# A change to a kernel

A Trainium2 kernel in Tile. Each change is traced through the code before it is run; then its result is given, and at the end why.

## The inputs

From the reference program:

~~~python
D_MODEL = 2048
BATCH = 1
SEQ = 512
DEPTH = 1
D_MIX = D_MODEL
HG_DK = 128
HG_DV = 128
HG_WIDTH = D_MIX // 2
HG_HEADS = HG_WIDTH // HG_DV
HG_QK = HG_HEADS * HG_DK
GDN_DK = 128
GDN_DV = 128
GDN_WIDTH = D_MIX - HG_WIDTH
GDN_HEADS = GDN_WIDTH // GDN_DV
GDN_QK = GDN_HEADS * GDN_DK
CONV_K = 4
CHUNK = 64
D_FF = 4 * D_MODEL
N_MOD = 6
EPS = 1e-6
HG_COLS = 2 * HG_QK + 2 * HG_WIDTH
GDN_CONV_CH = 2 * GDN_QK + GDN_WIDTH
GDN_COLS = GDN_CONV_CH + GDN_WIDTH + 2 * GDN_HEADS
IN_COLS = HG_COLS + GDN_COLS
kernel_name = "hybrid_hgrn2_gdn_parallel_heads_adaln"
_drawn_inputs = setup_inputs
def setup_inputs(seed: int = 0) -> dict:
    key = jax.random.key(seed)
    ks = jax.random.split(key, 20)
    f32 = jnp.float32
    nrm = lambda k, s, sc: jax.random.normal(k, s, f32) * sc
    gain = lambda k, s: 1.0 + 0.05 * jax.random.normal(k, s, f32)
    dtv = jnp.exp(jax.random.uniform(ks[13], (DEPTH, GDN_HEADS), f32, np.log(1e-3), np.log(1e-1)))
    return {
        "x": nrm(ks[0], (BATCH, SEQ, D_MODEL), 1.0),
        "c": nrm(ks[1], (BATCH, D_MODEL), 1.0),
        "w_ada": nrm(ks[2], (DEPTH, D_MODEL, N_MOD * D_MODEL), 0.5 * D_MODEL ** -0.5),
        "b_ada": nrm(ks[3], (DEPTH, N_MOD * D_MODEL), 0.02),
        "pre_mix_norm": gain(ks[4], (DEPTH, D_MODEL)),
        "post_mix_norm": gain(ks[5], (DEPTH, D_MODEL)),
        "pre_ffn_norm": gain(ks[6], (DEPTH, D_MODEL)),
        "post_ffn_norm": gain(ks[7], (DEPTH, D_MODEL)),
        "w_in": nrm(ks[8], (DEPTH, D_MODEL, IN_COLS), D_MODEL ** -0.5),
        "hg_lb_logits": nrm(ks[9], (DEPTH + 1, HG_HEADS, HG_DK), 0.5),
        "hg_norm": gain(ks[10], (DEPTH, HG_DV)),
        "gdn_conv_w": nrm(ks[11], (DEPTH, CONV_K, GDN_CONV_CH), CONV_K ** -0.5),
        "gdn_a_log": jnp.log(jax.random.uniform(ks[12], (DEPTH, GDN_HEADS), f32, 1.0, 16.0)),
        "gdn_dt_bias": dtv + jnp.log(-jnp.expm1(-dtv)),
        "gdn_norm": gain(ks[14], (DEPTH, GDN_DV)),
        "w_out": nrm(ks[15], (DEPTH, D_MIX, D_MODEL), D_MIX ** -0.5),
        "w_ff1": nrm(ks[16], (DEPTH, D_MODEL, D_FF), D_MODEL ** -0.5),
        "w_ff2": nrm(ks[17], (DEPTH, D_FF, D_MODEL), D_FF ** -0.5),
    }
def setup_inputs(seed=0):
    import zlib
    import numpy as np
    out = dict(_drawn_inputs(seed))
    spreads = {}
    factors = {'post_mix_norm': 3.543,
     'pre_ffn_norm': 3.63,
     'post_ffn_norm': 3.941,
     'hg_norm': 4.553,
     'gdn_norm': 5.726}
    for name, (base, spread) in spreads.items():
        noise = np.random.default_rng([zlib.crc32(name.encode()), seed]).standard_normal(out[name].shape)
        drawn = base * np.exp(spread * noise) if base else spread * noise
        out[name] = __import__('jax').numpy.asarray(drawn.astype(out[name].dtype))
    for name, factor in factors.items():
        out[name] = (out[name] * factor).astype(out[name].dtype)
    return out
~~~

## The kernel

This version passes the check below. Parts that the changes do not touch are left out, as marked.

~~~python
from contextlib import ExitStack
import concourse.bass as bass
import concourse.tile as tile
from concourse import mybir
from concourse._compat import with_exitstack
from concourse.masks import make_identity
F32 = mybir.dt.float32
F32R = mybir.dt.float32r
I16 = mybir.dt.int16
BF16 = mybir.dt.bfloat16
AF = mybir.ActivationFunctionType
ALU = mybir.AluOpType
P = 128
NADA = 2
ADV = 0.17
LP0 = 7
LP1 = 23
LP2 = 3
LATE = 20
AHEAD = 7
X_IN = 3.0
X_AT = 4
W_AT2 = 8
W_AT = 4
NLAST = 5
SLACK = 1.57
SLACK1 = 1.0
NV = 1
PJ = 3
LOOK = 6
T = 512
D = 2048
KT = D // P
NCH = T // P
NH = 8
DFF = 8192
EPS = 1e-6
GDN0 = 4096
C_HQ, C_HF, C_HI, C_HG = 0, 1024, 2048, 3072
C_GQ, C_GK, C_GV, C_GG, C_AB = 4096, 5120, 6144, 7168, 8192
# ... lines 41 to 43 left out
START_BLOCKS = G0 + H0 + G1 + H1
CUTS = [(0, 2, 0, 16), (2, 2, 0, 16), (4, 2, 0, 8), (6, 2, 0, 8), (4, 4, 8, 16),
        (8, 4, 0, 8), (12, 4, 0, 8), (8, 4, 8, 16), (12, 4, 8, 16)]
START_UNITS = [(k0, nk, START_BLOCKS[i : i + 8 // nk])
               for k0, nk, lo, hi in CUTS for i in range(lo, hi, 8 // nk)]
IN1_COLS = [cc + h * P for h in range(2, NH) for cc in (C_GK, C_GQ, C_GV, C_HF, C_HQ, C_HI, C_GG, C_HG)]
GROUPS = [(0,), (1,)] + [(k, k + 1) for k in range(2, KT, 2)]
SLOTS = [(g, j) for g, kts in enumerate(GROUPS) for j in range(4 * len(kts))]
ADA_REST = (4, 3, 2, 5)
# ... lines 53 to 83 left out
ORDER = (1, 2, 5, 6, 3, 7, 4)
# ... lines 85 to 103 left out
def first_sums(key, t, quarter):
    c, d, e, f = ((key, q, t) for q in ("11", "22", "12", "n"))
    return ([(c, quarter("11", t)), (d, quarter("22", t)), (e, quarter("12", t))],
            [("pool", e, d, e), ("pool", f, c, e)])
# ... lines 108 to 110 left out
        after = jobs[s + 1] if s + 1 < len(jobs) else None
# ... lines 112 to 122 left out
class WeightStream:
    def __init__(self, nc, pool, plan, load_ahead, split_ahead, bufs):
        self.nc, self.pool, self.plan = nc, pool, plan
        self.la, self.sa, self.bufs = load_ahead, split_ahead, bufs
        self.on_get = None
        self.on_load = None
        self.alt = None
        self.pool_l = ()
        self.nl = self.ns = self.ng = 0
        self.raw, self.hl = {}, {}
# ... lines 133 to 164 left out
    def _free(self):
        return self._tag() is not None
    def _load(self):
# ... lines 168 to 174 left out
        if hasattr(pool, "tile"):
            raw = pool.tile([P, 1024], F32, tag=tag, name=f"raw{i}", bufs=nb)
# ... lines 177 to 183 left out
    def _pair(self, i):
        kind = self.pairs.pop(0)
        self.pairs.append(kind)
        if kind is None:
            return (self.pool.tile([P, 1024], F32R, tag="wh", name=f"wh{i}", bufs=self.bufs[1]),
                    self.pool.tile([P, 1024], F32R, tag="wl", name=f"wl{i}", bufs=self.bufs[2]))
        if kind == "2":
            return (self.wide.tile([P, 1024], F32R, tag="wh2", name=f"wh{i}", bufs=1),
                    self.wide.tile([P, 1024], F32R, tag="wl2", name=f"wl{i}", bufs=1))
        w = self.wide.tile([P, 2048], F32R, tag=kind, name=f"w{i}", bufs=1)
        return w[:, :1024], w[:, 1024:]
    def _split(self):
# ... lines 196 to 203 left out
        if not step and len(e) > 2:
            if isinstance(self.alt, list):
                h, lo = self.alt.pop(0)
            else:
                h, lo = (self.alt.tile([P, 1024], F32R, tag=t, name=f"{t}{i}", bufs=e[2]) for t in ("wh", "wl"))
# ... lines 209 to 262 left out
):
    nc = tc.nc
    PSUM = bass.MemoryType.PSUM
# ... lines 266 to 269 left out
    const = ctx.enter_context(tc.tile_pool(name="const", bufs=1))
    big = ctx.enter_context(tc.tile_pool(name="big", bufs=1))
    wpool = ctx.enter_context(tc.tile_pool(name="wpool", bufs=2))
    dram = ctx.enter_context(tc.tile_pool(name="dram", bufs=1, space=bass.MemoryType.DRAM))
    def wrow(W, r, nb):
        return W[r // 256 * 4 + nb], 2
    start_blocks, start_units = START_BLOCKS, START_UNITS
    NB_FF = DFF // P
    RB = 4
    NR = NB_FF // RB
# ... lines 280 to 282 left out
    for i, col in enumerate(IN1_COLS):
        for hf in range(2):
            plan.append((("in1", col, hf), (Wi[len(start_units) + 2 * i + hf], 8)))
    OUT_PAIRS = [8, 0, 10, 2, 12, 4, 14, 6]
    SLOT = dict(zip([r + i for r in OUT_PAIRS for i in (0, 1)], [i for i in range(16) if i % 4] + [0, 4, 8, 12]))
    for nbs in ((0,), (0, 1), (2,), (3,)):
        for i, r in enumerate(OUT_PAIRS):
            for nb in nbs:
                e = (("out", r, nb), wrow(w_out, r * P, nb))
                other = (nb == 3 and i >= 8 - NLAST) or (nb == 0 and len(nbs) == 2 and i > 0)
                plan.append(e + (NLAST,) if other else e)
    for a in range(2):
# ... lines 295 to 297 left out
    def f1_quarter(r):
        return lambda q, t: w_ff1[2 * (RB * r + t + 2 * (int(q[1]) - 1)) + int(q[0]) - 1]
    def f2_quarter(rs, m):
        return lambda q, t: wrow(w_ff2, rs[t] * RB * P + (int(q[0]) - 1) * 256, m + 2 * (int(q[1]) - 1))[0]
    CHUNKS = [(r, r + 1) for r in range(0, NR, 2)]
    for r in range(1, NR):
# ... lines 304 to 310 left out
    psx = ctx.enter_context(tc.tile_pool(name="psx", bufs=1, space=PSUM))
    def bank(tag, name):
        return psx.tile([P, T], F32, tag=tag, name=name, bufs={"pj": PJ, "wg": 5 - PJ}.get(tag, 1))
    clock = [0.0]
    def mm(ps, lhsT, rhs, start=True, stop=True, cost=None, chain=False):
        nc.tensor.matmul(ps, lhsT=lhsT, rhs=rhs, start=start, stop=stop, skip_group_check=chain)
        n = 1
        for k in rhs.shape[1:]:
            n *= k
        if rhs.dtype == F32R:
            clock[0] += max(n, 256) / 512 * 0.2135
        else:
            m = lhsT.shape[1]
            clock[0] += max(n, m) / 512 * 0.87 if cost is None else cost
    def tp(ps, in_):
        nc.tensor.transpose(out=ps, in_=in_, identity=ident)
        clock[0] += 0.107
# ... lines 328 to 330 left out
    ident = const.tile([P, P], F32, name="ident")
    make_identity(nc, ident)
    ones = const.tile([P, P], F32, name="ones")
    nc.gpsimd.memset(ones, 1.0)
    onesr = const.tile([P, P], F32R, name="onesr")
    nc.gpsimd.tensor_copy(out=onesr, in_=ones)
    mhalf = const.tile([P, 16], F32, name="mhalf")
    nc.gpsimd.memset(mhalf, -0.5)
    triu = const.tile([P, P], F32, name="triu")
# ... lines 340 to 342 left out
    stril = const.tile([P, P], BF16, name="stril")
    blk16 = const.tile([P, P], BF16, name="blk16")
    blk16r = const.tile([P, P], F32R, name="blk16r")
    im16 = const.tile([P, 16], F32, name="im16")
    lmask = [const.tile([P, 64], BF16, name=f"lmask{l}") for l in range(6)]
    ident64 = const.tile([P, 64], BF16, name="ident64")
    blk64 = const.tile([P, 64], BF16, name="blk64")
# ... lines 350 to 378 left out
    hH = big.tile([P, KT, T], F32R, tag="hH", name="hH")
    hL = big.tile([P, KT, T], F32R, tag="hL", name="hL")
    vecT = const.tile([P, 114], F32, name="vecT")
    convT = const.tile([P, 96], F32, name="convT")
    c2 = const.tile([P, KT], F32, name="c2")
    sc1 = const.tile([P, KT], F32, name="sc1")
    shm = const.tile([P, KT], F32, name="shm")
    sc1f = const.tile([P, KT], F32, name="sc1f")
    shf = const.tile([P, KT], F32, name="shf")
    hga = const.tile([P, NH], F32, name="hga")
    hgan = const.tile([P, NH], F32, name="hgan")
    hgb = const.tile([P, NH], F32, name="hgb")
    hgb1 = const.tile([P, NH], F32, name="hgb1")
    nwh = const.tile([P, 2], F32, name="nwh")
    la = const.tile([P, NCH, NH], F32, name="la")
    beta = const.tile([P, NCH, NH], F32, name="beta")
    gcum = const.tile([P, NCH, NH], F32, name="gcum")
    eg = const.tile([P, NCH, NH], F32, name="eg")
    ekt = const.tile([P, NCH, NH], F32, name="ekt")
    tl = const.tile([P, NCH, NH], F32, name="tl")
    fold = const.tile([32, 16], F32, name="fold")
    def rsqrt_to(dst, src, scale, eps):
        n = src.shape[1]
        nc.vector.tensor_scalar(out=dst, in0=src, scalar1=scale, scalar2=eps, op0=ALU.mult, op1=ALU.add)
        nc.gpsimd.tensor_tensor(out=dst, in0=dst, in1=mhalf[:, :n], op=ALU.pow)
    def ada_load(alloc, seg, cb, r):
        a = alloc(f"ada{seg}_{cb}_{r}")
        nc.sync.dma_start(out=a, in_=w_ada[2 * len(SLOTS) + (ADA_REST.index(seg) * 4 + cb) * KT + r])
        return a
    def ada_vector(a, ncol, r0, nr, acc, first):
        for r in range(nr):
            av, cv = a[:, r * ncol : (r + 1) * ncol], c2[:, r0 + r : r0 + r + 1]
            if first and r == 0:
                nc.vector.tensor_scalar(out=acc, in0=av, scalar1=cv, scalar2=None, op0=ALU.mult)
            else:
                nc.vector.scalar_tensor_tensor(out=acc, in0=av, scalar=cv, in1=acc, op0=ALU.mult, op1=ALU.add)
    def ada_pool(a, ncol, r0, nr, acc, first, behind=None):
        if behind is not None:
            with tc.issue_after(behind):
                return ada_pool(a, ncol, r0, nr, acc, first)
        dst = acc if first else a
        for r in range(nr):
            s = slice(r * ncol, (r + 1) * ncol)
            nc.scalar.activation(out=dst[:, s], in_=a[:, s], func=AF.Copy, scale=c2[:, r0 + r : r0 + r + 1])
        if not first:
            nc.gpsimd.tensor_tensor(out=acc, in0=a, in1=acc, op=ALU.add)
    def column_sum(ps, i, a, w, start=True, stop=True):
        for g in range(2):
            s = slice(64 * g, 64 * (g + 1))
            mm(ps[s, i, : w.shape[1]], a[:, s], w, start, stop, cost=0.08)
    def total_of(ps, a, aH, aL):
        nc.scalar.copy(out=aH, in_=a)
        nc.vector.tensor_tensor(out=aL, in0=a, in1=aH.bitcast(F32), op=ALU.subtract)
        mm(ps, onesr, aH, True, False)
        mm(ps, onesr, aL, False, True)
    def mm3(ps, aH, aL, bH, bL, start, stop, chain=False):
        mm(ps, aH, bH, start, False, chain=chain)
        mm(ps, aH, bL, False, False, chain=chain)
        mm(ps, aL, bH, False, stop, chain=chain)
    partst = ExitStack()
    part_pool = partst.enter_context(tc.tile_pool(name="part", bufs=1))
    ada_pool_ = partst.enter_context(tc.tile_pool(name="adap", bufs=1))
    mixAst = ExitStack()
    mixA = mixAst.enter_context(tc.tile_pool(name="mixA", bufs=1))
    mixst = ExitStack()
    MIXA = ("up", "z", "th", "kT", "qT", "vT", "gate", "KS", "QP", "hf", "qs", "hv", "hgate")
    pools = {}
    def mt(tag, name, bufs=1, shape=(P, T), dt=F32):
        pool = mixA if tag in MIXA else pools["mix"]
        return pool.tile(list(shape), dt, tag=tag, name=name, bufs=bufs)
    heads = {}
    def conv_silu(u, blk, tag, name, bufs):
        up = mt("up", f"up{name}", 1, (P, T + 3))
        nc.gpsimd.memset(up[:, :3], 0.0)
        nc.scalar.copy(out=up[:, 3:], in_=u)
        z = mt("z", f"z{name}")
        nc.scalar.activation(out=z, in_=u, func=AF.Copy, scale=convT[:, 72 + blk : 73 + blk])
# ... lines 456 to 464 left out
    def gate_of(u, name, tag):
        th = mt("th", f"gth{name}")
        nc.scalar.activation(out=th, in_=u, func=AF.Tanh, scale=0.5)
        g = mt(tag, name)
        nc.vector.scalar_tensor_tensor(out=g, in0=th, scalar=1.0, in1=u, op0=ALU.add, op1=ALU.mult)
        return g
    def gpre(kind, h, u):
        d = heads.setdefault(("g", h), {})
        if kind == C_GK:
            d["k"] = conv_silu(u, 8 + h, "kT", f"kT{h}", 2)
            tokens.add(("gk", h))
        elif kind == C_GQ:
            d["q"] = conv_silu(u, h, "qT", f"qT{h}", 2)
        elif kind == C_GV:
            d["v"] = conv_silu(u, 16 + h, "vT", f"vT{h}", 1)
        else:
            d["g"] = gate_of(u, f"ggate{h}", "gate")
    def hpre(kind, h, u):
# ... lines 483 to 492 left out
        elif kind == C_HQ:
            d["qs"] = mt("qs", f"qs{h}")
            nc.scalar.copy(out=d["qs"], in_=u)
            d["QP"] = mt("QP", f"QP{h}")
            nc.vector.tensor_tensor(out=d["QP"], in0=u, in1=d["f"], op=ALU.mult)
            tokens.add(("hq", h))
        elif kind == C_HI:
            d["v"] = mt("hv", f"hvT{h}")
            nc.scalar.copy(out=d["v"], in_=u)
        else:
            d["g"] = gate_of(u, f"hgate{h}", "hgate")
    partial = {}
    startst = ExitStack()
    sp = startst.enter_context(tc.tile_pool(name="start", bufs=1))
    pools["mix"] = sp
    def sm(name):
        return bank("wh", name)
    craw = sp.tile([P, KT], F32, name="craw")
    nc.sync.dma_start(out=craw, in_=c[0].rearrange("(p r) -> p r", p=P))
    cth = sp.tile([P, KT], F32, name="cth")
    nc.scalar.activation(out=cth, in_=craw, func=AF.Tanh, scale=0.5)
    nc.vector.scalar_tensor_tensor(out=c2, in0=cth, scalar=1.0, in1=craw, op0=ALU.add, op1=ALU.mult)
    nc.vector.tensor_scalar(out=c2, in0=c2, scalar1=0.5, scalar2=None, op0=ALU.mult)
    oT = big.tile([P, 16, T], F32, tag="y", name="xo")
# ... lines 517 to 528 left out
    alog = sp.tile([P, NH], F32, name="alog")
    dtb = sp.tile([P, NH], F32, name="dtb")
    def late_loads():
        nc.sync.dma_start(out=cvr, in_=gdn_conv_w[0].rearrange("j (b n) -> (j b) n", n=P))
        nc.sync.dma_start(out=abraw, in_=Wab.rearrange("p (k n) -> p k n", n=16))
        nc.sync.dma_start(out=alog, in_=gdn_a_log[0].partition_broadcast(P))
        nc.sync.dma_start(out=dtb, in_=gdn_dt_bias[0].partition_broadcast(P))
    def late_consts():
        pv = sm("pv2")
        nc.tensor.transpose(out=pv[:, :96], in_=cvr, identity=ident[:96, :96])
        nc.scalar.copy(out=convT, in_=pv[:, :96])
    pv = sm("pv")
    nc.tensor.transpose(out=pv[:, :114], in_=vec, identity=ident[:114, :114])
    nc.scalar.copy(out=vecT, in_=pv[:, :114])
    b_shm, b_scm, b_shf, b_scf = (vecT[:, i * 16 : (i + 1) * 16] for i in range(4))
    w_pm, w_pf = vecT[:, 64:80], vecT[:, 80:96]
# ... lines 545 to 548 left out
    mx = sp.tile([P, NH], F32, name="mx")
    e0 = sp.tile([P, 2, NH], F32, name="e0")
    nc.vector.tensor_tensor(out=mx, in0=l0, in1=l1, op=ALU.max)
    nc.vector.tensor_tensor(out=e0[:, 0, :], in0=l0, in1=mx, op=ALU.subtract)
    nc.vector.tensor_tensor(out=e0[:, 1, :], in0=l1, in1=mx, op=ALU.subtract)
    nc.scalar.activation(out=e0, in_=e0, func=AF.Exp)
    nc.vector.tensor_tensor(out=mx, in0=e0[:, 0, :], in1=e0[:, 1, :], op=ALU.add)
# ... lines 556 to 561 left out
    ssx2 = sp.tile([P, 2, 4], F32, name="ssx2")
    ssx = sp.tile([P, 4], F32, name="ssx")
    junk = sp.tile([P, 1024], BF16, name="junkx")
    rstd = sp.tile([P, 4], F32, name="rstdx")
    stage = sp.tile([P, 4, T], F32, name="stage")
    R1 = sp.tile([P, T], F32, name="R1")
    xn = [xn4[:, tok, :] for tok in range(4)]
    early = {}
    def x_thread():
# ... lines 571 to 573 left out
        def spread(tok, dg):
            ts = slice(tok * P, (tok + 1) * P)
            mm(pr[:, ts], ones, dg)
            nc.vector.tensor_copy(out=R1[:, ts], in_=pr[:, ts])
        for tok in range(4):
            for hf in range(2):
# ... lines 580 to 582 left out
                nc.scalar.activation(out=junk, in_=xn4[:, tok, hf * 1024 : (hf + 1) * 1024], func=AF.Square,
                                     accum_out=ssx2[:, hf, tok : tok + 1])
                if hf == 0 and tok > 0:
                    spread(tok - 1, dg)
            nc.vector.tensor_tensor(out=ssx[:, tok : tok + 1], in0=ssx2[:, 0, tok : tok + 1],
                                    in1=ssx2[:, 1, tok : tok + 1], op=ALU.add)
            rsqrt_to(rstd[:, tok : tok + 1], ssx[:, tok : tok + 1], 1.0 / D, EPS)
            dg = sp.tile([P, P], F32, tag="dgx", bufs=2, name=f"dgx{tok}")
# ... lines 591 to 597 left out
    for i, bl in enumerate(start_blocks):
# ... lines 599 to 605 left out
        else:
            partial[bl] = part_pool.tile([P, T], F32, tag="part", bufs=6, name=f"part{nm}")
    npp = [0]
    after_get = []
    def src0(*bl):
        return partial[bl] if bl in partial else accs[bl]
# ... lines 612 to 626 left out
        for cb, bl in enumerate(bls):
# ... lines 628 to 651 left out
    gd = dram.tile([NCH * NH, P], F32, name="gd")
    def decay_terms():
# ... lines 654 to 663 left out
        nc.scalar.copy(out=abT, in_=pab[:32, :])
# ... lines 665 to 669 left out
        ab = sp.tile([P, NCH, 16], F32, name="ab")
        nc.vector.tensor_copy(out=ab, in_=pf[:, :64].rearrange("p (c n) -> p c n", c=NCH))
        yy = sp.tile([P, NCH, NH], F32, name="yy")
        ee = sp.tile([P, NCH, NH], F32, name="ee")
# ... lines 674 to 694 left out
        gT = sp.tile([32, P], F32, name="gT")
# ... lines 696 to 701 left out
    STAGE = ["up", "z", "th", "kT", "qT", "kT", "qT", "vT", "gate", "KS", "QP", "hf", "qs", "hv"]
# ... lines 703 to 705 left out
    def on_load(us):
        dma[0] = max(dma[0], clock[0]) + us
    def ada_slot(i):
        g, j = SLOTS[i]
        t = []
        for k in range(2):
            n = (2 * i + k) % (len(STAGE) + NADA)
            name = f"adas{g}_{j}_{k}"
            if n < NADA:
                a = sp.tile([P, 512], F32, tag="adas", bufs=NADA, name=name)
# ... lines 716 to 723 left out
    def ada_thread():
        nl = 0
        for i, (g, j) in enumerate(SLOTS):
# ... lines 727 to 748 left out
            if j == 0:
                sums[g] = [sp.tile([P, n], F32, tag=f"asum{n}", name=f"asum{n}_{g}", bufs=2)
# ... lines 751 to 758 left out
    def x_transposes(ps, kt):
        for tok in range(4):
            tp(ps[:, tok * P : (tok + 1) * P], xn[tok][:, kt * P : (kt + 1) * P])
# ... lines 762 to 809 left out
    def run(recs, fill, wait, slack):
        recs = [[t, 0.0, None] for t in recs]
        while recs or (fill is not None and not wait):
            for t in recs:
                if t[2] is not None and t[2] in tokens:
# ... lines 815 to 836 left out
    def pj(name):
        return bank("pj", name)
    def pw(name, tag="wg"):
        return bank(tag, name).rearrange("p (c n) -> p c n", c=NCH)
    def pwh(name):
        return pw(name, "wh")
    def pq(name, tag="sg"):
        return bank(tag, name)[:, :P]
    def bc(v, n=P):
        return v.unsqueeze(2).broadcast_to([P, NCH, n])
    def halves(ps, lhsT, rhs, gs=(0, 1)):
        for ch in range(NCH):
            for g in gs:
                s = slice(64 * g, 64 * (g + 1))
                mm(ps[s, ch, :64], lhsT(s, ch), rhs(s, ch), cost=0.11 if g == 0 else 0.055)
    def bm(m, n=P):
        return m.unsqueeze(1).broadcast_to([P, NCH, n])
    def c3(t):
        return t.rearrange("p (c n) -> p c n", c=NCH)
    def project(col, out):
        ps = pj(f"pj{col}")
        for hf in range(2):
            wH, wL = ws.get(("in1", col, hf))
            for kk in range(8):
                kt = hf * 8 + kk
                mm3(ps, wH[:, kk, :], wL[:, kk, :], hH[:, kt, :], hL[:, kt, :], kt == 0, kt == KT - 1)
                yield 0
        out.append(ps)
# ... lines 865 to 880 left out
    def gdn_decay(h):
        E = mt("E", f"E{h}", 1, (P, NCH, P))
        nc.sync.dma_start(out=E, in_=gd.rearrange("(c h) n -> h c n", h=NH)[h].partition_broadcast(P))
        heads.setdefault(("g", h), {})["E"] = E
    def gdn_solve(h):
# ... lines 886 to 927 left out
        for x, n, i0 in (("X1", 16, 0), ("X2", 8, 8)):
            XH = mt(x, f"{x}H{h}", 1, (P, NCH, n, 8), F32R)
            XL = mt("ya" if n == 16 else "Ud", f"{x}L{h}", 1, (P, NCH, n, 8), F32R)
# ... lines 931 to 959 left out
    def gdn_rec(h):
# ... lines 961 to 981 left out
        def values():
            pv = pw(f"pvv{h}")
            for ch in range(NCH):
                tp(pv[:, ch, :], vT[:, ch * P : (ch + 1) * P])
            vb = mt("vb", f"vb{h}", 1, (P, NCH, P))
            nc.vector.tensor_tensor(out=vb, in0=pv, in1=bc(rb), op=ALU.mult)
            tokens.add(("v", h))
            d["vb"] = vb
        def queries():
            ssq = mt("ssq", f"ssq{h}", 1, (P, NCH))
            pqq = pw(f"pqq{h}")
            for ch in range(NCH):
                tp(pqq[:, ch, :], qT[:, ch * P : (ch + 1) * P])
            for ch in range(NCH):
                nc.scalar.activation(out=junk, in_=pqq[:, ch, :], func=AF.Square, accum_out=ssq[:, ch : ch + 1])
            rqs = mt("rqs", f"rqs{h}", 1, (P, NCH))
            rsqrt_to(rqs, ssq, 1.0, 4 * EPS)
            nc.vector.tensor_scalar(out=rqs, in0=rqs, scalar1=P ** -0.5, scalar2=None, op0=ALU.mult)
            d["rqs"] = rqs
        for l, extra in ((4, values), (5, queries)):
            py = pw(f"py{h}_{l}")
            halves(py, lambda s, ch: Ap[s, ch, s], lambda s, ch: Ud[s, ch, :])
            Y = mt("ya", f"Y{h}_{l}", 1, (P, NCH, P))[:, :, :64]
# ... lines 1005 to 1018 left out
        U = mt("U", f"U{h}", 1, (P, NCH, P))
        nc.gpsimd.memset(U[64:, :, :64], 0.0)
        nc.scalar.copy(out=U[:64, :, :64], in_=Ud[:64])
        nc.scalar.copy(out=U[64:, :, 64:], in_=Ud[64:])
        py = pw(f"py{h}_6")
        for ch in range(NCH):
            mm(py[:64, ch, :64], Ap[64:, ch, :64], Ud[64:, ch, :])
        Y = mt("ya", f"Y{h}_6", 1, (P, NCH, P))[:, :, :64]
# ... lines 1027 to 1035 left out
        S = None
        for ch in range(NCH):
            cs = slice(ch * P, (ch + 1) * P)
            if ch == 0:
                R = vb[:, 0, :]
            else:
                p1 = pq(f"p1_{h}_{ch}")
                mm(p1, kT[:, cs], S)
                R = mt("R", f"R{h}_{ch}", 2, (P, P))
# ... lines 1045 to 1049 left out
            vn = mt("vn", f"vn{h}_{ch}", 2, (P, P))
            nc.scalar.copy(out=vn, in_=p2)
            yield 1.5
            if ch < NCH - 1:
# ... lines 1054 to 1063 left out
            if ch > 0:
                mm(po[:, 1, :], qT[:, cs], S)
            if ch < NCH - 1:
                S = Sn
# ... lines 1068 to 1075 left out
    def gdn_fin(h):
        yield "gate_g", h
        d = heads.pop(("g", h))
        yield from finish_head(f"g{h}", 8 + h, d["osb"], d["sso"], nwh[:, 1:2], d["g"], d["rqs"])
        tokens.add(("gfin", h))
    def hg_rec(h):
# ... lines 1082 to 1085 left out
        pd = pwh(f"pd{h}")
        halves(pd, lambda s, ch: KS[:, ch * P + s.start : ch * P + s.stop],
               lambda s, ch: qs[:, ch * P + s.start : ch * P + s.stop])
        nc.vector.tensor_tensor(out=hd, in0=pd[:, :, :64], in1=bm(ident64, 64), op=ALU.mult)
        nc.gpsimd.memset(at[64:, :, :64], 0.0)
        yield 0.8
        tot = f
        for l in range(7):
# ... lines 1094 to 1096 left out
            if l < 6:
                halves(pa, lambda s, ch: KS[:, ch * P + s.start : ch * P + s.stop],
                       lambda s, ch: QP[:, ch * P + s.start : ch * P + s.stop])
                nc.vector.copy_predicated(out=hd, mask=bm(lmask[l].bitcast(I16), 64), data=pa[:, :, :64])
            else:
                for ch in range(NCH):
                    mm(pa[:64, ch, :64], KS[:, ch * P : ch * P + 64], QP[:, ch * P + 64 : (ch + 1) * P])
                nc.scalar.copy(out=at[:64, :, 64:], in_=pa[:64, :, :64])
                nc.scalar.copy(out=at[:64, :, :64], in_=hd[:64])
                nc.scalar.copy(out=at[64:, :, 64:], in_=hd[64:])
            tv = tot[:, : 2 * nb].rearrange("p (n two) -> p n two", two=2)
            q4 = QP.rearrange("p (n two b) -> p n two b", two=2, b=b)
# ... lines 1109 to 1120 left out
        vk = mt("hvk", f"hvk{h}", 1, (P, NCH, P))
        nc.scalar.copy(out=vk, in_=pv)
        tokens.add(("hv", h))
        yield 1.56
# ... lines 1125 to 1127 left out
        kk = mt("hkk", f"hk{h}", 1, (P, NCH, P))
        nc.scalar.copy(out=kk[:, : NCH - 1], in_=pk[:, : NCH - 1])
        yield 1.5
        osb = at
        sso = mt("hsso", f"hsso{h}", 1, (P, NCH))
        junk = mt("hjunk", f"hjunk{h}", 1, (P, P), BF16)
        S = None
        for ch in range(NCH):
            cs = slice(ch * P, (ch + 1) * P)
            if ch < NCH - 1:
                p4 = pq(f"hp4_{h}_{ch}", "sh")
# ... lines 1139 to 1147 left out
            if ch > 0:
                mm(po, QP[:, cs], S, False, True)
            if ch < NCH - 1:
                S = Sn
# ... lines 1152 to 1156 left out
    def hg_fin(h):
        yield "gate_h", h
        d = heads.pop(("h", h))
        yield from finish_head(f"h{h}", h, d["osb"], d["sso"], nwh[:, 0:1], d["g"])
        tokens.add(("hfin", h))
    gacc = []
    def ada_tile(name):
        return part_pool.tile([P, T], F32, tag="part", bufs=6, name=name)
    def ada_chunks():
        for seg in (4, 3, 2):
            for cb in range(4):
                for r in range(KT):
                    yield seg, cb, r
    def ada_rest():
        todo = list(ada_chunks())
        tiles = {}
        accs_ = {}
        late = []
        def finish(seg, cb, acc):
            if seg == 2:
                bgt = ada_tile(f"bgt{cb}")[0:1, :]
                nc.sync.dma_start(out=bgt, in_=b_ada[:, 2 * D + cb * 512 : 2 * D + (cb + 1) * 512])
                nc.gpsimd.tensor_tensor(out=acc[0:1, :], in0=acc[0:1, :], in1=bgt, op=ALU.add)
                gacc.append(acc)
                return
            dst, bias = (sc1f, b_scf) if seg == 4 else (shf, b_shf)
            pc = bank("sh", f"pca{seg}_{cb}").rearrange("p (k n) -> p k n", n=64)
            for k in range(4):
                column_sum(pc, k, acc[:, k * P : (k + 1) * P], ones[:, :64])
            ks = slice(4 * cb, 4 * cb + 4)
            nc.vector.tensor_tensor(out=dst[:, ks], in0=pc[:, 0:4, 0], in1=bias[:, ks], op=ALU.add)
            if seg == 4:
                nc.vector.tensor_tensor(out=dst[:, ks], in0=dst[:, ks], in1=w_pf[:, ks], op=ALU.mult)
        for i, (seg, cb, r) in enumerate(todo):
            for s2, c2_, r2 in todo[i : i + LOOK]:
                if (s2, c2_, r2) not in tiles:
                    if r2 == 0:
                        accs_[(s2, c2_)] = ada_tile(f"aacc{s2}_{c2_}")
                    tiles[(s2, c2_, r2)] = ada_load(
                        lambda n: ada_pool_.tile([P, T], F32, tag="ada", bufs=LOOK + 1, name=n),
                        s2, c2_, r2)
            acc = accs_[(seg, cb)]
            ada_pool(tiles.pop((seg, cb, r)), 512, r, 1, acc, r == 0, ws.cast)
            if late and i >= late[0][0]:
                finish(*late.pop(0)[1:])
            if r == KT - 1:
                late.append((i + 5, seg, cb, acc))
            yield
        for e in late:
            finish(*e[1:])
    gfd = dram.tile([1, D], F32, name="gfd")
    mids = []
    def ada_gtf():
        seq = [(cb, r) for cb in range(4) for r in range(KT)]
        queue, late, acc = [], [], None
        def finish(cb, acc):
            cs = slice(cb * 512, (cb + 1) * 512)
            wp = ada_tile(f"wpostf{cb}")
            nc.sync.dma_start(out=wp[0:1, :], in_=post_ffn_norm[0:1, cs])
            ps = bank("wg", f"pgf{cb}")
            gsplit = mids[0].tile([P, 2, T], F32R, tag="xr", bufs=3, name=f"gsplit{cb}")
            total_of(ps, acc, gsplit[:, 0, :], gsplit[:, 1, :])
            nc.vector.tensor_tensor(out=wp[0:1, :], in0=ps[0:1, :], in1=wp[0:1, :], op=ALU.mult)
            nc.sync.dma_start(out=gfd[0:1, cs], in_=wp[0:1, :])
        for i in range(len(seq) + LOOK):
            if i < len(seq):
                queue.append(ada_load(lambda n: ada_pool_.tile([P, T], F32, tag="ada", bufs=LOOK + 1, name=n),
                                      5, *seq[i]))
            if i >= LOOK:
                cb, r = seq[i - LOOK]
                if r == 0:
                    acc = ada_tile(f"aaccf{cb}")
                ada_pool(queue.pop(0), 512, r, 1, acc, r == 0, ws.cast)
                if r == KT - 1:
                    bgt = ada_tile(f"bgf{cb}")[0:1, :]
                    nc.sync.dma_start(out=bgt, in_=b_ada[:, 5 * D + cb * 512 : 5 * D + (cb + 1) * 512])
                    nc.gpsimd.tensor_tensor(out=acc[0:1, :], in0=acc[0:1, :], in1=bgt, op=ALU.add)
                    late.append((i + 4, cb, acc))
            if late and i >= late[0][0]:
                finish(*late.pop(0)[1:])
            yield
        for e in late:
            finish(*e[1:])
    gsteps = ada_gtf()
    steps = ada_rest()
    pace = {"on": False, "n": 0, "done": 0}
    total = sum(1 for e in plan if e[0][0] == "in1") - 12
    def on_get():
        if not pace["on"]:
            return
        pace["n"] += 1
        while pace["done"] * total < pace["n"] * 192:
            pace["done"] += 1
            next(steps, None)
    ws.on_get = on_get
    def gdn_thread():
        for h in range(NH):
            yield "solve", h
            yield "gpre", h
            yield 1.27 * (h == 0)
            yield from gdn_rec(h)
            yield from gdn_fin(h)
    def solve_thread():
        for h in range(NH):
            if h > 0:
                yield "levels", h - 1
            gdn_decay(h)
            yield "gk", h
            yield "started", 0
            yield 3.45
            yield from gdn_solve(h)
    def hg_thread():
        for h in range(NH):
            yield "hq", h
            yield "hpre", h
            yield 3.0
            yield from hg_rec(h)
            yield from hg_fin(h)
    def out_mm(ps, w, r, tok, start, stop):
        ts = slice(tok * P, (tok + 1) * P)
        for i in range(2):
            mm3(ps, oH[:, SLOT[r + i], ts], oL[:, SLOT[r + i], ts], w[0][:, i, :], w[1][:, i, :],
                start and i == 0, stop and i == 1)
    def finish(bls):
        for bl in sorted(bls, key=lambda b: b[2] != C_GG and b[2] in (C_GQ, C_GV)):
            u = src0(*bl)
            if bl[1] == 0:
                (hpre if bl[0] == "h" else gpre)(bl[2], 0, u)
        for key, tok in (((*G0[2],), ("gpre", 0)), ((*G0[3],), ("gate_g", 0)), ((*H0[1],), ("started", 0)),
                         ((*H0[2],), ("hpre", 0)), ((*H0[3],), ("gate_h", 0))):
            if key in bls:
                tokens.add(tok)
    def fill_thread():
        for i, (k0, nk, bls) in enumerate(start_units):
            yield from start_unit(i)
            if k0 + nk < KT:
                continue
            after_get.append(lambda bls=bls: finish(bls))
        while after_get:
            after_get.pop(0)()
        pending = []
        def flush(n):
            while True:
                for p in [p for p in pending if p[0] is None or p[0] in tokens]:
                    pending.remove(p)
                    p[1](*p[2:5])
                    if p[5] is not None:
                        tokens.add(p[5])
                held = [p for p in pending if p[6]]
                if len(held) <= n:
                    return
                yield held[0][0]
# ... lines 1309 to 1316 left out
        for h in range(2, NH):
# ... lines 1318 to 1322 left out
            for need, f, cc, tok in todo:
                yield from flush(PJ - 1)
                out = []
                yield from project(cc + h * P, out)
                pending.append((need, f, cc, h, out.pop(), tok, True))
        yield from flush(0)
        assert not pending
        for _ in steps:
            pass
        ws.on_get = None
        for cb in range(4):
            cs = slice(cb * 512, (cb + 1) * 512)
            wp = ada_tile(f"wpost{cb}")
            nc.sync.dma_start(out=wp, in_=post_mix_norm[0, cs].partition_broadcast(P))
            ps = pj(f"pgw{cb}")
            mm(ps, ones, gacc[cb])
            nc.vector.tensor_tensor(out=gacc[cb], in0=ps, in1=wp, op=ALU.mult)
        def on_get():
            for _ in range(2):
                next(gsteps, None)
        ws.on_get = on_get
        ps3 = [pj(f"pout0_{tok}") for tok in range(3)]
        for i, r in enumerate(OUT_PAIRS):
            for j in (r, r + 1):
                yield ("gfin", j - 8) if r >= 8 else ("hfin", j)
                sl = SLOT[j]
                nc.scalar.copy(out=oH[:, sl, :], in_=oT[:, sl, :])
                nc.vector.tensor_tensor(out=oL[:, sl, :], in0=oT[:, sl, :], in1=oH[:, sl, :].bitcast(F32),
                                        op=ALU.subtract)
            w = ws.get(("out", r, 0))
            for tok in range(3):
# ... lines 1354 to 1356 left out
    after = []
    oH = big.tile([P, 16, T], F32R, tag="hH", name="oH")
    oL = big.tile([P, 16, T], F32R, tag="hL", name="oL")
    ET = mybir.EngineType
# ... lines 1361 to 1366 left out
    pools["mix"] = mixst.enter_context(tc.tile_pool(name="mix", bufs=1))
# ... lines 1368 to 1371 left out
    x2d = dram.tile([T, D], F32, name="x2d")
    gd = [dram.tile([7, P, 2, T], F32, name=f"gd{r}") for r in range(NR)]
    with ExitStack() as st:
        mp = st.enter_context(tc.tile_pool(name="mid", bufs=1))
        ws.alt = mp
        mids.append(mp)
        z = big.tile([P, 4, D], F32, tag="y", name="z")
        ssy = mp.tile([P, 4, 4], F32, name="ssy")
        ssm = mp.tile([P, 2, 4], F32, name="ssm")
        rsm = mp.tile([P, 2, 4], F32, name="rsm")
        junk = mp.tile([P, 1024], BF16, name="junkm")
        def scaled(ps, tok, nb):
            nc.scalar.activation(out=junk[:, :512], in_=ps, func=AF.Square, accum_out=ssy[:, tok, nb : nb + 1])
            nc.vector.tensor_tensor(out=z[:, tok, nb * 512 : (nb + 1) * 512], in0=ps, in1=gacc[nb], op=ALU.mult)
        def post_norm(tok):
            nc.vector.tensor_reduce(out=ssm[:, 0, tok : tok + 1], in_=ssy[:, tok, :],
                                    axis=mybir.AxisListType.X, op=ALU.add)
            rsqrt_to(rsm[:, 0, tok : tok + 1], ssm[:, 0, tok : tok + 1], 1.0 / D, EPS)
        def residual(tok):
            for hf in range(2):
                xr = mp.tile([P, 1024], F32, tag="xr", bufs=3, name=f"xr{tok}_{hf}")
                cs = slice(hf * 1024, (hf + 1) * 1024)
                nc.sync.dma_start(out=xr, in_=xf[tok * P : (tok + 1) * P, cs])
                nc.vector.scalar_tensor_tensor(out=z[:, tok, cs], in0=z[:, tok, cs], scalar=rsm[:, 0, tok : tok + 1],
                                               in1=xr, op0=ALU.mult, op1=ALU.add)
                nc.scalar.activation(out=junk, in_=z[:, tok, cs], func=AF.Square,
                                     accum_out=ssy[:, tok, hf : hf + 1])
            nc.vector.tensor_tensor(out=ssm[:, 1, tok : tok + 1], in0=ssy[:, tok, 0:1], in1=ssy[:, tok, 1:2],
                                    op=ALU.add)
            rsqrt_to(rsm[:, 1, tok : tok + 1], ssm[:, 1, tok : tok + 1], 1.0 / D, EPS)
        def pre_norm(tok):
            dg = mp.tile([P, P], F32, tag="dg", name=f"dg{tok}", bufs=2)
            nc.vector.tensor_scalar(out=dg, in0=ident, scalar1=rsm[:, 1, tok : tok + 1], scalar2=None, op0=ALU.mult)
            if tok == 0:
                after.append(bank("wh", "pr"))
            nc.tensor.matmul(after[1][:, tok * P : (tok + 1) * P], lhsT=ones, rhs=dg, start=True, stop=True)
            nc.sync.dma_start(out=x2d[tok * P : (tok + 1) * P, :], in_=z[:, tok, :])
# ... lines 1409 to 1442 left out
    with ExitStack() as st:
        fp = st.enter_context(tc.tile_pool(name="ff", bufs=1))
        def stage(name, shape=(P, 1024)):
            return fp.tile(list(shape), F32, tag="st", bufs=2, name=name)
        R = fp.tile([P, T], F32, tag="wl2", bufs=1, name="R")
        nc.vector.tensor_copy(out=R, in_=after[1])
        hs = [fp.tile([P, 1024], F32, tag=t, bufs=nb, name=f"hs{t}{i}") for t, nb in (("rc", 4), ("raw2", 3), ("wh2", 1))
              for i in range(nb)]
        PLACE = {1: 0, 2: 1, 4: 2, 3: 3}
        def xbuf(i, q, name):
            return fp.tile([P, 2048], F32R, tag=f"x{i}{q}", bufs=1, name=name)
        x50 = xbuf(5, 0, "wa")
        ws.alt = [(x50[:, :1024], x50[:, 1024:])]
        for kt in range(KT):
# ... lines 1457 to 1460 left out
            if kt == 0:
                hA = big.tile([P, 4, 8, 256], F32R, tag="hH", name="hA")
                hB = big.tile([P, 4, 8, 256], F32R, tag="hL", name="hB")
# ... lines 1464 to 1473 left out
        Y = big.tile([P, 8192], F32, tag="y", name="Y")
        y2 = Y.rearrange("p (t n) -> p t n", t=4)
        nx, ny, nz = [0], [0], [0]
        def xbank(name):
            nx[0] += 1
            return bank(("pj", "pj", "pj", "wh")[(nx[0] - 1) % 4], name)
        def ybank(name):
            return bank("wg", name)
        def zbank(name):
            nz[0] += 1
            return bank(("sg", "sh")[nz[0] % 2], name)
        Yv = Y.rearrange("p (s j n) -> p s j n", s=16, j=2)
        S = Yv[:, 8:12]
        def gslots(r):
            return Yv[:, r % 2 * 4 : r % 2 * 4 + 4]
        def squared(v):
            nc.scalar.activation(out=v, in_=v, func=AF.Square)
        def g_sums(r):
            G = gslots(r)
            nc.vector.tensor_tensor(out=S[:, 0], in0=G[:, 3], in1=G[:, 0], op=ALU.subtract)
            nc.vector.scalar_tensor_tensor(out=S[:, 1], in0=S[:, 0], scalar=-1.0, in1=G[:, 1],
                                           op0=ALU.mult, op1=ALU.subtract)
            nc.vector.tensor_tensor(out=S[:, 2], in0=G[:, 1], in1=G[:, 0], op=ALU.subtract)
            nc.vector.scalar_tensor_tensor(out=S[:, 3], in0=S[:, 1], scalar=-1.0, in1=G[:, 2],
                                           op0=ALU.mult, op1=ALU.subtract)
        def split_to(src, H, L):
            nc.scalar.copy(out=H.bitcast(F32R), in_=src)
            nc.vector.tensor_tensor(out=L.bitcast(F32R), in0=src, in1=H, op=ALU.subtract)
        parts = {}
        def g_split(r, grp):
            G = gslots(r)
# ... lines 1505 to 1515 left out
            H, L = (Yv[:, 12:15], G[:, 1:4]) if r < NR - 1 else (Yv[:, 1:4], Yv[:, 12:15])
# ... lines 1517 to 1519 left out
        def g_store(r, grp):
            for i0, i1, h, v in parts.pop((r, grp)):
                nc.sync.dma_start(out=gd[r][i0:i1, :, h, :].rearrange("s p n -> p s n"),
                                  in_=v.rearrange("p s j n -> p s (j n)"))
        A = {}
        def h_sums():
# ... lines 1526 to 1530 left out
            for kp in range(4):
# ... lines 1532 to 1540 left out
                for i, src, eng in ((5, s1[:, 0], nc.vector), (6, s1[:, 1], nc.vector), (7, s2[:, 0], nc.gpsimd),
                                    (3, s2[:, 1], nc.gpsimd)):
                    H, L = A[i]
# ... lines 1544 to 1546 left out
        def ff1_plain():
            pss_ = [xbank(f"pf0_{j}") for j in range(RB)]
            halves_ = h_sums()
            def part(j, a, w, k):
                q = slice(1, 3) if a else slice(0, 4, 3)
                mm3(pss_[j].rearrange("p (t n) -> p t n", t=2), w[0][:, k, :], w[1][:, k, :], hA[:, q, k, :],
                    hB[:, q, k, :], a == 0 and k == 0, a == 1 and k == 7)
# ... lines 1554 to 1568 left out
            G = gslots(0)
# ... lines 1570 to 1579 left out
        def ff1(r):
            G = gslots(r)
            xs = [xbank(f"px{r}_{u}") for u in range(2)]
            ys, es = [None] * 2, [stage(f"e{r}_{u}", (P, 4, 256)) for u in range(2)]
            for idx, i in enumerate(ORDER):
# ... lines 1585 to 1590 left out
                if r == NR - 1:
                    if idx == 4:
                        n2 = [fp.tile([P, 2048], F32, tag=t, bufs=1, name=f"n2{t}") for t in ("x51", "x61")]
# ... lines 1594 to 1596 left out
                    if idx == 6:
                        g_split(r, 1)
                        n3 = fp.tile([P, 2048], F32, tag="x71", bufs=1, name="n3")
# ... lines 1600 to 1635 left out
        def load_c(c, n):
            if c == len(CHUNKS):
                return
            kind, b = ring.pop(0)
            ring.append((kind, b))
            i = ORDER2[n]
            v = xbuf(5, 0, "cx") if kind == "x50" else {"A": hA, "B": hB}[kind][:, b].rearrange("p k n -> p (k n)")
            v = cs_[(c, i)] = v.rearrange("p (h j n) -> p h j n", h=2, j=4)
            for d, r in enumerate(CHUNKS[c]):
                nc.sync.dma_start(out=v[:, :, 2 * d : 2 * d + 2, :].rearrange("p h j n -> p h (j n)").bitcast(F32),
                                  in_=gd[r][SLOT2[i]])
        WHEN = {(0, 0): (0, 5), (0, 2): (0, 6), (0, 4): (1, 0), (0, 6): (1, 1), (1, 1): (1, 2), (1, 3): (1, 3),
# ... lines 1648 to 1705 left out
        ssz = fp.tile([P, 4, 4], F32, name="ssz")
        ssf = fp.tile([P, 4], F32, name="ssf")
        rsf = fp.tile([P, 4], F32, name="rsf")
        xr, Gf, junk, zl = [], [], [], []
        def weigh(tok, nb, eng):
            yv = y2[:, tok, nb * 512 : (nb + 1) * 512]
            nc.scalar.activation(out=junk[0], in_=yv, func=AF.Square, accum_out=ssz[:, tok, nb : nb + 1])
            eng.tensor_tensor(out=yv, in0=yv, in1=Gf[0][:, nb * 512 : (nb + 1) * 512], op=ALU.mult)
        def norm(tok):
            nc.vector.tensor_reduce(out=ssf[:, tok : tok + 1], in_=ssz[:, tok, :], axis=mybir.AxisListType.X, op=ALU.add)
            rsqrt_to(rsf[:, tok : tok + 1], ssf[:, tok : tok + 1], 1.0 / D, EPS)
        def add_norm(tok, i, n, other=False):
            rs = rsf[:, tok : tok + 1]
            cs = slice(i * D // n, (i + 1) * D // n)
            yv = zl[0] if (tok, n, i) == (3, 4, 1) else y2[:, tok, cs]
            xv = xr[tok][2 * i // n][:, i % (n // 2) * D // n : (i % (n // 2) + 1) * D // n]
            if other:
                nc.scalar.activation(out=yv, in_=yv, func=AF.Copy, scale=rs)
                nc.gpsimd.tensor_tensor(out=yv, in0=yv, in1=xv, op=ALU.add)
            else:
                nc.vector.scalar_tensor_tensor(out=yv, in0=yv, scalar=rs, in1=xv, op0=ALU.mult, op1=ALU.add)
            nc.sync.dma_start(out=outf[tok * P : (tok + 1) * P, cs], in_=yv)
        def fetch_x(tok, v):
            xr.append([v[:, :1024], v[:, 1024:]])
            for h in range(2):
                nc.sync.dma_start(out=xr[tok][h], in_=x2d[tok * P : (tok + 1) * P, h * 1024 : (h + 1) * 1024])
        def spot(kind, b):
            return {"A": hA, "B": hB}[kind][:, b].rearrange("p k n -> p (k n)").bitcast(F32)
        def hook(c, m, i, tb=None, ps=None):
            if (c, m) != (len(CHUNKS) - 1, 1):
                return False
            if tb is None:
                if i == 1:
                    assert [k for k, _ in ring[:2]] == ["A", "B"] and cs_[(c, 2)] is not None
                    Gf.append(fp.tile([P, D], F32, tag="x51", bufs=1, name="Gf"))
# ... lines 1741 to 1743 left out
                    tail = fp.tile([P, 1024], F32, tag="rc", bufs=4, name="tail")
# ... lines 1745 to 1792 left out
_INS = ['x', 'c', 'w_ada', 'b_ada', 'pre_mix_norm', 'post_mix_norm', 'pre_ffn_norm', 'post_ffn_norm',
        'w_in', 'hg_lb_logits', 'hg_norm', 'gdn_conv_w', 'gdn_a_log', 'gdn_dt_bias', 'gdn_norm',
        'w_out', 'w_ff1', 'w_ff2']
_OUTS = [((1, 512, 2048), 'float32')]
def kernel(**inputs):
# ... lines 1798 to 1804 left out
    for name in _INS:
        a = _np.ascontiguousarray(by_tiles(name, _np.asarray(inputs[name])))
        arrays[f"in_{name}_dram"] = a
        args.append(nc.dram_tensor(f"in_{name}_dram", a.shape, _mybir.dt.from_np(a.dtype), kind="ExternalInput").ap())
    for i, (shape, dtype) in enumerate(_OUTS):
        dt = _mybir.dt.from_np(_np.dtype(dtype))
        args.append(nc.dram_tensor(f"out_{i}_dram", shape, dt, kind="ExternalOutput").ap())
# ... lines 1812 to 1814 left out
    got = tuple(r.results[0][f"out_{i}_dram"] for i in range(len(_OUTS)))
    return got[0]
~~~

## The check

Each version is built for the chip and then run in the instruction-level simulator with its race detector on. The run must end, and the outputs must be finite and agree with the reference within bounds. A version can fail by a data race, a semaphore race, a deadlock, NaN or inf, wrong values, a read of memory that it has not written, or a refusal by the build. The simulator fills memory that was never written with NaN and refuses most reads of bytes that still belong to an earlier tile. Tile gives a tile its slot at its first write; tiles of one tag take their slots in the order in which the code first writes them, while other ready work may be reordered; a deadlock over slots is found when the kernel is built.

## Change 1, to the kernel above

~~~diff
--- before.py
+++ after.py
@@ -426,9 +426,7 @@
         for g in range(2):
             s = slice(64 * g, 64 * (g + 1))
             mm(ps[s, i, : w.shape[1]], a[:, s], w, start, stop, cost=0.08)
-    def total_of(ps, a, aH, aL):
-        nc.scalar.copy(out=aH, in_=a)
-        nc.vector.tensor_tensor(out=aL, in0=a, in1=aH.bitcast(F32), op=ALU.subtract)
+    def total_of(ps, aH, aL):
         mm(ps, onesr, aH, True, False)
         mm(ps, onesr, aL, False, True)
     def mm3(ps, aH, aL, bH, bL, start, stop, chain=False):
@@ -1209,20 +1207,23 @@
     def ada_gtf():
         seq = [(cb, r) for cb in range(4) for r in range(KT)]
         queue, late, acc = [], [], None
-        def finish(cb, acc):
-            cs = slice(cb * 512, (cb + 1) * 512)
+        def parts(cb, acc):
             wp = ada_tile(f"wpostf{cb}")
-            nc.sync.dma_start(out=wp[0:1, :], in_=post_ffn_norm[0:1, cs])
+            nc.sync.dma_start(out=wp[0:1, :], in_=post_ffn_norm[0:1, cb * 512 : (cb + 1) * 512])
+            g = mids[0].tile([P, 2, T], F32R, tag="gs", bufs=1, name=f"gsplit{cb}")
+            nc.scalar.copy(out=g[:, 0, :], in_=acc)
+            nc.vector.tensor_tensor(out=g[:, 1, :], in0=acc, in1=g[:, 0, :].bitcast(F32), op=ALU.subtract)
+            return cb, wp, g
+        def finish(cb, wp, g):
             ps = bank("wg", f"pgf{cb}")
-            gsplit = mids[0].tile([P, 2, T], F32R, tag="xr", bufs=3, name=f"gsplit{cb}")
-            total_of(ps, acc, gsplit[:, 0, :], gsplit[:, 1, :])
+            total_of(ps, g[:, 0, :], g[:, 1, :])
             nc.vector.tensor_tensor(out=wp[0:1, :], in0=ps[0:1, :], in1=wp[0:1, :], op=ALU.mult)
-            nc.sync.dma_start(out=gfd[0:1, cs], in_=wp[0:1, :])
-        for i in range(len(seq) + LOOK):
+            nc.sync.dma_start(out=gfd[0:1, cb * 512 : (cb + 1) * 512], in_=wp[0:1, :])
+        for i in range(len(seq) + LOOK + 7):
             if i < len(seq):
                 queue.append(ada_load(lambda n: ada_pool_.tile([P, T], F32, tag="ada", bufs=LOOK + 1, name=n),
                                       5, *seq[i]))
-            if i >= LOOK:
+            if queue and i >= LOOK:
                 cb, r = seq[i - LOOK]
                 if r == 0:
                     acc = ada_tile(f"aaccf{cb}")
@@ -1231,12 +1232,14 @@
                     bgt = ada_tile(f"bgf{cb}")[0:1, :]
                     nc.sync.dma_start(out=bgt, in_=b_ada[:, 5 * D + cb * 512 : 5 * D + (cb + 1) * 512])
                     nc.gpsimd.tensor_tensor(out=acc[0:1, :], in0=acc[0:1, :], in1=bgt, op=ALU.add)
-                    late.append((i + 4, cb, acc))
+                    late.append((i + 6, lambda cb=cb, acc=acc: parts(cb, acc)))
             if late and i >= late[0][0]:
-                finish(*late.pop(0)[1:])
+                got = late.pop(0)[1]()
+                if got is not None:
+                    late.append((i + 8, lambda got=got: finish(*got)))
             yield
         for e in late:
-            finish(*e[1:])
+            e[1]()
     gsteps = ada_gtf()
     steps = ada_rest()
     pace = {"on": False, "n": 0, "done": 0}
~~~

### Trace

1. Diff, hunk by hunk.
 - `total_of` loses its parameter `a` and the two lines that made `aH` and `aL`; only the two `onesr` matmuls stay.
 - `finish(cb, acc)` becomes `parts(cb, acc)` plus `finish(cb, wp, g)`. The split tile moves from tag "xr", bufs=3, to a new tag "gs", bufs=1, in the same pool `mids[0]`. `wp` (tag "part", bufs=6) is now made in `parts` and read in `finish`; the bank stays "wg".
 - The loop grows from `len(seq) + LOOK` to `len(seq) + LOOK + 7`, and the consumer is guarded by `queue and`.
 - `late` now holds closures: `parts` at i+6, then `finish` 8 steps later; the tail calls `e[1]()`.

2. Do the loop indices hold? LOOK is 6 and seq has 64 entries, so i runs 0 to 76. Loads are appended for i = 0..63. Pops start at i = 6, when the queue holds 7, and the 64th pop is at i = 69, which reads `seq[63]`. At i = 70 the queue is empty and `if queue and i >= LOOK` skips. No index passes 63.

3. Do the delayed jobs run once each, in order? For cb = 0, r = 15 is consumed at i = 21. `parts(0)` runs at 27 and returns a tuple, so `finish(0)` is due at 35. For cb = 1, r = 15 is at 37, `parts(1)` at 43, `finish(1)` at 51. For cb = 2: 53, 59, 67. For cb = 3: 69, 75, and a finish due at 83. The list never holds two entries, since 35 < 37.
 For cb = 3, `parts(3)` falls at 75, inside the loop, and `finish(3)` is left in `late` for the tail, where `e[1]()` runs it. Had `parts(3)` itself been left for the tail, its result would have been dropped; 75 ≤ 76 closes that.

4. Are closures bound correctly? `lambda cb=cb, acc=acc:` and `lambda got=got:` bind by default value. This matters because `acc` is rebound one step after the append. The outer name `parts = {}` belongs to the enclosing function, and the local `def parts` inside `ada_gtf` hides it only there, so `g_split` and `g_store` still see the dictionary.

5. Does `mids[0]` exist at the first `parts`? `on_get` advances two steps per get. The eight `("out", r, 0)` gets of the fill thread give i = 0..15. `parts(0)` at i = 27 is the 28th step, at get 14. The old first use was at i = 25, the 26th step, at get 13. The new first use is later than one that already found the pool.

6. Does the generator reach its end? The plan has 8 + 16 + 8 + 8 = 40 out entries, so up to 80 steps. The new generator needs 78 `next` calls (77 yields, then the tail), at get 39; the old one needed 71, at get 36. Where the "out" gets after the fill thread are made is left out, and so is any final drain; the arithmetic from the plan leaves room.

7. Tag "part", six slots: can the longer-lived `wp` close a cycle? The four `gacc` tiles are live until `scaled` reads them, so count two spare slots.
 - Order of first writes: aaccf0 (i=6), bgf0 (21), aaccf1 (22), wpostf0 (27), bgf1 (37), aaccf2 (38), wpostf1 (43). The old order was the same sequence, with wpostf0 at 25.
 - wpostf0 at 27 finds the four `gacc`, aaccf0 and aaccf1, so it waits for aaccf0. Its last readers are the `scalar.copy` and the vector subtract in the same `parts`. They read `acc` and write `g`, not `wp`, and run on other engines than the load's queue, so the release does not depend on the waiter.
 - bgf1 at 37 needs wpostf0 free. Its last use, the store to `gfd`, is in `finish(0)` at 35, earlier in the code. A middle trip: bgf2 at 53 after `finish(1)` at 51. The last: bgf3 at 69 after `finish(2)` at 67. With the finish a few steps later it would have come after its own waiter; 35 < 37 closes it.

8. Tag "gs", one slot. `g` of cb = 1 is first written at 43; the last readers of `g` of cb = 0 are the matmuls of `finish(0)` at 35. At 59 the previous finish was 51, and at 75 it was 67. Each release lies earlier in the code than the next first write, so one slot suffices.

9. Tag "wg" has 5 − 3 = 2 banks. The `pgf` requests move from gets 13, 21, 29, 36 to 18, 26, 34, 39. Group ends are at gets 8, 24, 32 and 40. The banks the later groups take are left out. If a group holds both, `pgf` waits for that group's evacuation, which needs neither `g` nor `wp`; `pgf` depends only on earlier work. Two requests, 34 and 39, then fall into the last group, and `parts(3)` waits for `pgf2`; this is a chain, not a cycle. The bank is evacuated by the vector multiply, tracked as before.

10. Are data and order right? `g[:, 0, :]` is written by ScalarE in F32R, then read through `bitcast(F32)` by VectorE into `g[:, 1, :]`; both halves are fully written, [P, 512], before the matmuls. The bias add into `acc[0:1, :]` precedes the append, hence `parts`. `total_of` opens with start=True and closes with stop=True on one bank, so values equal the old ones. Operands are SBUF for the split, and one PSUM input for the multiply. The Tile dependencies cover ScalarE to VectorE to TensorE; the removed lines carried no explicit waits. No other printed caller of `total_of` uses four arguments; left-out callers are not guessed at.

11. Space. "gs" adds 2·512·4 = 4096 bytes per partition to "mid", while "xr" keeps three slots of 4096 for `residual`. Visible holders nearby: "big" 96 KiB, "part" 12, "adap" 14, "xr" 12, the `alt` pairs up to about 40 if NLAST is their buffer count, plus small tiles and junk. That is about 181 KiB with the new tile, before the constants and "wpool". The depth of "wpool" and which pools are closed by then are left out, so the total cannot be formed. This is a real doubt, but no printed line shows an overflow.

12. Weighing. The indices, closure binding, slot orders and values all close. The riskiest new access is `wp` with `g` held across eight steps in tags of six slots and one slot; `finish(cb)` at 16cb+35 before bgf of cb+1 at 16cb+37 closes it. The remaining risk is the extra 4 KiB in "mid". The forecast is that the version will pass.

Verdict before the run: it passes the check (chance of passing: 74 in 100).

### Result

The version passed the check. It also gave the right result on a Trainium2 chip.

## Why change 1 passed

A near version produced NaN or inf:

~~~text
NonfiniteError: gfd_185 has 65536 nan elements, 25%
~~~

From that version to this one:

~~~diff
--- before.py
+++ after.py
@@ -1214,5 +1214,5 @@
             nc.scalar.copy(out=g[:, 0, :], in_=acc)
             nc.vector.tensor_tensor(out=g[:, 1, :], in0=acc, in1=g[:, 0, :].bitcast(F32), op=ALU.subtract)
-            return wp, g
+            return cb, wp, g
         def finish(cb, wp, g):
             ps = bank("wg", f"pgf{cb}")
@@ -1237,5 +1237,5 @@
                 got = late.pop(0)[1]()
                 if got is not None:
-                    late.append((i + 8, lambda cb=cb, got=got: finish(cb, *got)))
+                    late.append((i + 8, lambda got=got: finish(*got)))
             yield
         for e in late:
~~~

The easiest break is the column index. A job made by `parts` runs its `finish` eight steps later, while the consumer rebinds `cb` through `cb, r = seq[i - LOOK]`. `return cb, wp, g` carries the block's own index, and `lambda got=got: finish(*got)` hands it on.

The near version wrote `lambda cb=cb, got=got: finish(cb, *got)`, so the default was taken when `parts` had just run. At i = 27 `seq[21]` gives cb = 1, at 43 `seq[37]` gives 2, at 59 `seq[53]` gives 3, and at 75 it is still 3. The four results went to blocks 1, 2, 3 and 3 of `gfd`; columns 0 to 511 were never stored. The message fits: `gfd` has 2048 columns, a quarter is 512, and 512 × 128 = 65536, which points to a read broadcast over 128 partitions (likely the `Gf` load, left out).

That a default argument is evaluated when the lambda is made is Python's rule; that unwritten memory holds NaN comes from the check. `finish(0)` at 35 also precedes bgf1 at 37, and `finish(1)` at 51 precedes the next `g` at 59.

The trace in hindsight. Step 4 came nearest to deciding: it found both lambdas bound by default value, but named only `acc` as the rebound name. The index `cb`, rebound at the same step and already advanced when `parts` runs, was not followed to `gfd`; that is the fault of the near version. Steps 3, 7 and 8 recount correctly (27/35, 43/51, 59/67, 75/tail) and close the slot orders. Step 6 left the final drain open and step 11 the space total, both on left-out lines; the build and the run settle them, since the tail stored its block and 4096 more bytes fit. The group overlap of "wg" in step 9 also rested on left-out banks; no deadlock came.

To carry over. When a job in a generator is split in two and the second half is queued later, check at which step each captured loop name is bound, and that the index of the final store belongs to the data it stores.
